# A change to a kernel

A Trainium2 kernel in Tile. Each change is traced through the code before it is run; then its result is given, and at the end why.

## The inputs

From the reference program:

~~~python
D_MODEL = 1024
BATCH = 1
SEQ = 4096
DEPTH = 1
A_DK = 128
A_DV = 128
A_HEADS = D_MODEL // (2 * A_DV)
CONV_K = 4
B_DK = 128
B_DV = 128
B_HEADS = D_MODEL // (2 * B_DV)
ROPE_BASE = 10000.0
CHUNK = 64
N_GROUPS = 8
EXPERTS_PER_GROUP = 8
N_EXPERTS = N_GROUPS * EXPERTS_PER_GROUP
TOP_K = 2
D_EXPERT = 256
EPS = 1e-6
A_QK = A_HEADS * A_DK
A_V = A_HEADS * A_DV
A_CONV = 2 * A_QK + A_V
B_QK = B_HEADS * B_DK
B_V = B_HEADS * B_DV
D_MIX = A_V + B_V
IN_SIZES = (A_QK, A_QK, A_V, A_V, A_HEADS, A_HEADS, B_QK, B_QK, B_V, B_V)
D_IN = sum(IN_SIZES)
kernel_name = "hybrid_deltanet_retention_hmoe"
_drawn_inputs = setup_inputs
def setup_inputs(seed: int = 0) -> dict:
    key = jax.random.key(seed)
    ks = jax.random.split(key, 20)
    f32 = jnp.float32
    def nrm(k, shape, scale):
        return jax.random.normal(k, shape, f32) * scale
    def gain(k, shape):
        return 1.0 + 0.02 * jax.random.normal(k, shape, f32)
    x = nrm(ks[0], (BATCH, SEQ, D_MODEL), 1.0)
    attn_norm = gain(ks[1], (DEPTH, D_MODEL))
    w_in = nrm(ks[2], (DEPTH, D_MODEL, D_IN), D_MODEL ** -0.5)
    conv_a = nrm(ks[3], (DEPTH, CONV_K, A_CONV), CONV_K ** -0.5)
    a_log = jnp.log(jax.random.uniform(ks[4], (DEPTH, A_HEADS), f32, 1.0, 16.0))
    dt = jnp.exp(jax.random.uniform(ks[5], (DEPTH, A_HEADS), f32, math.log(1e-3), math.log(1e-1)))
    dt_bias = dt + jnp.log(-jnp.expm1(-dt))
    norm_a = gain(ks[6], (DEPTH, A_DV))
    norm_b = gain(ks[7], (DEPTH, B_V))
    w_out = nrm(ks[8], (DEPTH, D_MIX, D_MODEL), D_MIX ** -0.5)
    ffn_norm = gain(ks[9], (DEPTH, D_MODEL))
    w_router_group = nrm(ks[10], (DEPTH, D_MODEL, N_GROUPS), D_MODEL ** -0.5)
    w_router_expert = nrm(ks[11], (DEPTH, D_MODEL, N_EXPERTS), D_MODEL ** -0.5)
    w_gate = nrm(ks[12], (DEPTH, N_EXPERTS, D_MODEL, D_EXPERT), D_MODEL ** -0.5)
    w_up = nrm(ks[13], (DEPTH, N_EXPERTS, D_MODEL, D_EXPERT), D_MODEL ** -0.5)
    w_down = nrm(ks[14], (DEPTH, N_EXPERTS, D_EXPERT, D_MODEL), D_EXPERT ** -0.5)
    final_norm = gain(ks[15], (D_MODEL,))
    return {"x": x, "attn_norm": attn_norm, "w_in": w_in, "conv_a": conv_a,
            "a_log": a_log, "dt_bias": dt_bias, "norm_a": norm_a, "norm_b": norm_b,
            "w_out": w_out, "ffn_norm": ffn_norm, "w_router_group": w_router_group,
            "w_router_expert": w_router_expert, "w_gate": w_gate, "w_up": w_up,
            "w_down": w_down, "final_norm": final_norm}
def setup_inputs(seed=0):
    import zlib
    import numpy as np
    out = dict(_drawn_inputs(seed))
    spreads = {}
    factors = {'norm_a': 14.963, 'norm_b': 15.061, 'final_norm': 8.196, 'ffn_norm': 5.98}
    for name, (base, spread) in spreads.items():
        noise = np.random.default_rng([zlib.crc32(name.encode()), seed]).standard_normal(out[name].shape)
        drawn = base * np.exp(spread * noise) if base else spread * noise
        out[name] = jnp.asarray(drawn.astype(out[name].dtype))
    for name, factor in factors.items():
        out[name] = (out[name] * factor).astype(out[name].dtype)
    return out
~~~

## The kernel

This version passes the check below. Parts that the changes do not touch are left out, as marked.

~~~python
import math
from contextlib import ExitStack
import numpy as np
import concourse.bass as bass
import concourse.tile as tile
from concourse import mybir
F32 = mybir.dt.float32
F32R = mybir.dt.float32r
BF = mybir.dt.bfloat16
I32 = mybir.dt.int32
AF = mybir.ActivationFunctionType
OP = mybir.AluOpType
PSUM = bass.MemoryType.PSUM
DRAM = bass.MemoryType.DRAM
P = 128
D = 1024
KC = D // P
T = 512
# ... lines 19 to 24 left out
NEXP, NGRP, EPG, DE = 64, 8, 8, 256
LEVELS = (1, 2, 4, 8, 16, 32, 64)
C_ID, C_UT, C_ONE, C_NEG = 0, 128, 256, 384
# ... lines 28 to 31 left out
C_N = C_CB + 512
def constants(S):
    i = np.arange(P)
    J, I = np.meshgrid(i, i, indexing="ij")
# ... lines 36 to 48 left out
    pos = np.arange(S, dtype=np.float32)
# ... lines 50 to 54 left out
def rows(ap, off, pat):
    return bass.AP(tensor=ap.tensor, offset=ap.offset + off, ap=pat)
def mixer(tc, x, attn_norm, w_in, conv_a, a_log, dt_bias, norm_a, norm_b, cst, rope, mixed):
    nc = tc.nc
    S = x.shape[-2]
    DIN = w_in.shape[-1]
    with ExitStack() as ctx:
        cp = ctx.enter_context(tc.tile_pool(name="c", bufs=1))
        wp = ctx.enter_context(tc.tile_pool(name="w", bufs=2))
        xp = ctx.enter_context(tc.tile_pool(name="x", bufs=2))
        hp = ctx.enter_context(tc.tile_pool(name="h", bufs=1))
        gp = ctx.enter_context(tc.tile_pool(name="g", bufs=2))
        sp = ctx.enter_context(tc.tile_pool(name="s", bufs=2))
        pacc = ctx.enter_context(tc.tile_pool(name="pa", bufs=2, space=PSUM))
        ptr = ctx.enter_context(tc.tile_pool(name="pt", bufs=2, space=PSUM))
        psm = ctx.enter_context(tc.tile_pool(name="ps", bufs=4, space=PSUM))
        C = cp.tile([P, C_N], F32, name="cst")
        nc.sync.dma_start(C, cst)
        ident = C[:, C_ID:C_ID + P]
# ... lines 74 to 80 left out
        pp = ptr.tile([P, 512], F32, name="tr")
# ... lines 82 to 104 left out
        def load_w(c0, n):
            wh = wp.tile([P, KC, 264], F32R, name="wh")
            wl = wp.tile([P, KC, 264], F32R, name="wl")
            for k in range(KC):
                if k % 4 == 0:
                    raw = wp.tile([P, 4, 264], F32, name="wraw")
                    nc.sync.dma_start(raw[:, :, :n], rows(w_in, c0 + k * P * DIN, [[DIN, P], [P * DIN, 4], [1, n]]))
                sc = pcol[:, 48 + k:49 + k]
# ... lines 113 to 134 left out
        def silu_gate(a, nrm, n):
            th = gp.tile([P, 256], F32, name="th", bufs=1)
# ... lines 137 to 141 left out
        def norm_out(po, e, gs, t0, col):
            ss = sp.tile([P, 2], F32, name="ss", bufs=4)
            jk = sp.tile([P, P], BF, name="jk", bufs=2)
# ... lines 145 to 153 left out
        for sb in range(S // T):
            t0 = sb * T
            st = sp.tile([P, 8], F32, name="st")
# ... lines 157 to 165 left out
                    tr = ptr.tile([P, 4, P], F32, name="tr")
# ... lines 167 to 242 left out
def gdn_pair(tc, sb, pr, co, gs, qkv, vt, L):
    nc = tc.nc
    sp, gp, ptr, psm, ex, Sa = L["sp"], L["gp"], L["ptr"], L["psm"], L["ex"], L["Sa"]
    ident, neg, C, norm_out = L["ident"], L["neg"], L["C"], L["norm_out"]
    BETA, GC, NEGC, EGC, DEC, ELAST = range(6)
    t0 = sb * T
    col = lambda w, c, h: co[:, w, 4 * c + h:4 * c + h + 1]
# ... lines 250 to 254 left out
    jk = sp.tile([P, P], BF, name="jk", bufs=2)
    for i, h in enumerate(hs):
        tr = ptr.tile([P, NT, P], F32, name="tr")
# ... lines 258 to 262 left out
        tr = ptr.tile([P, NT, P], F32, name="tr")
# ... lines 264 to 276 left out
    at, qd, am = [], [], []
    for i, h in enumerate(hs):
        tr = ptr.tile([P, NT, P], F32, name="tr")
# ... lines 280 to 283 left out
        tr = ptr.tile([P, NT, P], F32, name="tr")
# ... lines 285 to 293 left out
        a_ = gp.tile([P, NT, P], F32, name="at")
# ... lines 295 to 308 left out
    X, U = [None, None], [None, None]
    idb = ident[:, None, :].to_broadcast([P, NT, P])
    for li, m in enumerate(LEVELS):
        lv = C[:, C_LV + li * P:C_LV + li * P + P][:, None, :].to_broadcast([P, NT, P])
        mts = []
        for i in range(2):
            mt = gp.tile([P, NT, P], F32, name="mt", bufs=2)
            nc.gpsimd.tensor_tensor(mt, at[i], lv, op=OP.mult)
            mts.append(mt)
        for i in range(2):
# ... lines 319 to 321 left out
                tr = ptr.tile([P, NT, P], F32, name="tr")
                for c in range(NT):
                    nc.tensor.transpose(tr[:, c], u[:, c], ident)
                xx = gp.tile([P, NT, P], F32, name="X")
# ... lines 326 to 331 left out
            ws = gp.tile([P, NT, P], F32, name="ws")
# ... lines 333 to 366 left out
def ret_pair(tc, sb, pr, L):
    nc = tc.nc
    sp, gp, ptr, psm, Sb = L["sp"], L["gp"], L["ptr"], L["psm"], L["Sb"]
    ident, utri, C, norm_out = L["ident"], L["utri"], L["C"], L["norm_out"]
# ... lines 371 to 376 left out
    for c0 in (QB, KB):
        w = load_w(c0 + 256 * pr, 256)
        for i in range(NT):
            a = proj_n(w, i, 256)[:, :256].rearrange("p (h s d) -> p h s d", h=2, s=2)
            b = sp.tile([P, 2, 2, 64], F32, name="rb")
# ... lines 382 to 384 left out
            nc.vector.tensor_tensor(o.rearrange("p h s d -> p (h s) d"), a.rearrange("p h s d -> p (h s) d"),
                                    cos[:, None, :].to_broadcast([P, 4, 64]), op=OP.mult)
            for s in range(2):
                nc.vector.tensor_tensor(b[:, :, s], a[:, :, 1 - s], sin[:, s:s + 1].to_broadcast([P, 2, 64]), op=OP.mult)
            nc.gpsimd.tensor_tensor(o.rearrange("p h s d -> p (h s d)"), o.rearrange("p h s d -> p (h s d)"),
                                    b.rearrange("p h s d -> p (h s d)"), op=OP.add)
            qk.append(o.rearrange("p h s d -> p h (s d)"))
    vs = []
    w = load_w(VB + 256 * pr, 256)
    for i in range(NT):
        a = proj_n(w, i, 256)
        v = gp.tile([P, 2, P], F32, name="rv", bufs=5)
        for j, h in enumerate(hs):
            nc.scalar.activation(v[:, j], a[:, j * P:j * P + P], AF.Copy, scale=C[:, C_CV + h:C_CV + h + 1])
        vs.append(v)
    w = load_w(GB + 256 * pr, 256)
    gs = []
    for i in range(NT):
        a = proj_n(w, i, 256)
        gs.append(silu_gate(a, nrow[:, 128 + 256 * pr:384 + 256 * pr].rearrange("p (a b) -> p a b", a=1), 1))
    for c in range(NT):
        q, k = qk[c], qk[NT + c]
        tr = ptr.tile([P, 4, P], F32, name="tr")
        for j in range(2):
            nc.tensor.transpose(tr[:, j], q[:, j], ident)
            nc.tensor.transpose(tr[:, 2 + j], k[:, j], ident)
        qkt = gp.tile([P, 4, P], F32, name="qkt")
        nc.scalar.activation(qkt, tr, AF.Copy)
# ... lines 413 to 415 left out
        am = gp.tile([P, 2, P], F32, name="ram")
        nc.vector.tensor_tensor(am, pA, utri[:, None, :].to_broadcast([P, 2, P]), op=OP.mult)
        po = psm.tile([P, 2, P], F32, name="sm")
        for j, h in enumerate(hs):
            nc.tensor.matmul(po[:, j], qkt[:, j], Sb[:, h], start=True, stop=False)
            nc.tensor.matmul(po[:, j], am[:, j], vs[c][:, j], start=False, stop=True)
        pS = psm.tile([P, 2, P], F32, name="sm")
        for j, h in enumerate(hs):
            nc.tensor.matmul(pS[:, j], k[:, j], vs[c][:, j], start=True, stop=True)
        s = Sb[:, hs[0]:hs[0] + 2]
        nc.vector.tensor_tensor(s, pS, s, op=OP.add)
# ... lines 427 to 439 stand in the diff
    c = np.zeros((P, C2_N), np.float32)
    c[:64, C2_LT:C2_LT + 64] = i[None, :64] < i[:64, None]
    c[:, C2_I64:C2_I64 + 64] = i[None, :64]
    c[:, C2_TH:C2_TH + 32] = 128.0 * i[None, :32]
    c[:, C2_REV:C2_REV + 8] = 8.0 - i[None, :8]
    c[:, C2_P] = i
# ... lines 446 to 453 stand in the diff
        self.hi, self.lo = hi, lo
def mm3(nc, out, pairs):
    n = len(pairs)
    for i, (a, b) in enumerate(pairs):
        nc.tensor.matmul(out, a.hi, b.hi, start=(i == 0), stop=False)
        nc.tensor.matmul(out, a.hi, b.lo, start=False, stop=False)
        nc.tensor.matmul(out, a.lo, b.hi, start=False, stop=(i == n - 1))
def post(tc, x, mixed, w_out, ffn_norm, wrg, wre, cst2, x1, tab, perm, info, out):
    nc = tc.nc
    S = x.shape[-2]
    with ExitStack() as ctx:
        cp = ctx.enter_context(tc.tile_pool(name="c1", bufs=1))
        wp = ctx.enter_context(tc.tile_pool(name="w1", bufs=2))
        ap = ctx.enter_context(tc.tile_pool(name="a1", bufs=2))
        sp = ctx.enter_context(tc.tile_pool(name="s1", bufs=2))
        pacc = ctx.enter_context(tc.tile_pool(name="pa1", bufs=3, space=PSUM))
        ptr = ctx.enter_context(tc.tile_pool(name="pt1", bufs=3, space=PSUM))
        psm = ctx.enter_context(tc.tile_pool(name="ps1", bufs=2, space=PSUM))
        C = cp.tile([P, C2_N], F32, name="cst2")
        nc.sync.dma_start(C, cst2)
        ident = C[:, C2_ID:C2_ID + P]
        usb = cp.tile([P, P], BF, name="usb")
        nc.vector.tensor_copy(usb, C[:, C2_US:C2_US + P])
        oneb = cp.tile([P, P], BF, name="oneb")
        nc.vector.tensor_copy(oneb, C[:, C2_ONE:C2_ONE + P])
        ex = cp.tile([P, 8], F32, name="ex")
        nc.gpsimd.memset(ex, -0.5)
        zt = cp.tile([P, 512], F32, name="zt")
        nc.gpsimd.memset(zt, 0.0)
        n = NEXP * (S + P) * 8 // (P * 512)
        nc.sync.dma_start(bass.AP(tensor=tab.tensor, offset=tab.offset, ap=[[n * 512, P], [512, n], [1, 512]]),
                                  zt[:, None, :].to_broadcast([P, n, 512]))
        n = S * D // (P * 512)
        nc.sync.dma_start(bass.AP(tensor=out.tensor, offset=out.offset, ap=[[n * 512, P], [512, n], [1, 512]]),
                          zt[:, None, :].to_broadcast([P, n, 512]))
        prow = cp.tile([8, P], F32, name="prow1")
        nc.sync.dma_start(prow, rows(ffn_norm, 0, [[P, 8], [1, P]]))
        pc = cp.tile([P, 8], F32, name="pcol1")
        pp = ptr.tile([P, 4, P], F32, name="tr")
        nc.tensor.transpose(pp[:, 0, :8], prow, ident[:8, :8])
        nc.vector.tensor_copy(pc, pp[:, 0, :8])
        wrr = cp.tile([P, KC, 72], F32, name="wrr")
        nc.sync.dma_start(wrr[:, :, 0:8], rows(wrg, 0, [[8, P], [P * 8, KC], [1, 8]]))
        nc.sync.dma_start(wrr[:, :, 8:72], rows(wre, 0, [[64, P], [P * 64, KC], [1, 64]]))
        wr = Split(cp.tile([P, KC, 72], F32R, name="wrh"), cp.tile([P, KC, 72], F32R, name="wrl"))
        for k in range(KC):
            nc.vector.tensor_scalar(wrr[:, k], wrr[:, k], pc[:, k:k + 1], None, op0=OP.mult)
        nc.scalar.activation(wr.hi, wrr, AF.Copy)
        nc.vector.tensor_tensor(wr.lo, wrr, wr.hi.bitcast(F32), op=OP.subtract)
        wo = Split(cp.tile([P, KC, D], F32R, name="woh"), cp.tile([P, KC, D], F32R, name="wol"))
        for k in range(KC):
            raw = wp.tile([P, D], F32, name="wraw1", bufs=3)
# ... lines 506 to 515 left out
                tr = ptr.tile([P, 4, P], F32, name="tr")
# ... lines 517 to 522 left out
        for sb in range(S // T):
            t0 = sb * T
            rst = sp.tile([P, 8], F32, name="rst")
            xT = Split(ap.tile([P, KC, T], F32R, name="xh", bufs=1), ap.tile([P, KC, T], F32R, name="xl", bufs=1))
# ... lines 527 to 549 left out
            tr = ptr.tile([P, 4, P], F32, name="tr")
            for i in range(NT):
                nc.tensor.transpose(tr[:, i, :72], lt[:, i * P:i * P + P], ident[:72, :72])
            L = sp.tile([P, NT, 72], F32, name="L")
# ... lines 554 to 556 left out
            def t4(n=None):
                cnt[0] += 1
                return sp.tile([P, NT] if n is None else [P, NT, n], F32, name=f"r{cnt[0]}")
# ... lines 560 to 577 left out
            gl = L[:, :, 0:8]
            gmx, gk, goh = first_max(gl)
# ... lines 580 to 604 left out
            for oh in (oh1, oh2):
                o = sp.tile([P, NT, 8, 8], BF, name=f"OH{len(OH)}")
                nc.vector.tensor_tensor(o, goh[:, :, :, None].to_broadcast([P, NT, 8, 8]),
                                        oh[:, :, None, :].to_broadcast([P, NT, 8, 8]), op=OP.mult)
                OH.append(o.rearrange("p t g e -> p t (g e)"))
            ob = sp.tile([P, NT, 64], BF, name="ob")
# ... lines 611 to 617 left out
            pos = [t4(), t4()]
            for o, q in zip(OH, pos):
                tm = t4(64)
                nc.vector.tensor_tensor(tm, pf, o, op=OP.mult)
                nc.vector.tensor_reduce(q, tm, axis=AX, op=OP.add)
            osum = sp.tile([P, 64], F32, name="osum")
            nc.vector.tensor_reduce(osum, ob.rearrange("p t e -> p e t"), axis=AX, op=OP.add)
            nc.vector.tensor_add(oaf, oaf, osum)
            nc.vector.tensor_copy(oacc, oaf)
            R = sp.tile([P, 2, NT, 8], F32, name="R")
            nc.gpsimd.iota(R[:, 0, :, 0], pattern=[[P, NT]], base=t0, channel_multiplier=1,
                           allow_small_or_imprecise_dtypes=True)
            nc.gpsimd.iota(R[:, 1, :, 0], pattern=[[P, NT]], base=t0, channel_multiplier=1,
                           allow_small_or_imprecise_dtypes=True)
            nc.gpsimd.memset(R[:, :, :, 5:6], 1.0)
            nc.gpsimd.memset(R[:, :, :, 6:8], 0.0)
            di = sp.tile([P, 2, NT], I32, name="di")
            for j in range(2):
                nc.vector.tensor_copy(R[:, j, :, 1], E[1 - j])
                nc.vector.tensor_copy(R[:, j, :, 2], pos[1 - j])
                nc.vector.tensor_copy(R[:, j, :, 3], (w1, w2)[j])
                nc.vector.tensor_copy(R[:, j, :, 4], rst[:, 4:8])
                nc.vector.scalar_tensor_tensor(di[:, j], E[j], float(S + P), pos[j], op0=OP.mult, op1=OP.add)
            for j in range(2):
                for i in range(NT):
                    st = nc.gpsimd.indirect_dma_start(
                        out=tab, out_offset=bass.IndirectOffsetOnAxis(ap=di[:, j, i:i + 1], axis=0),
                        in_=R[:, j, i], in_offset=None)
                    for o in scat:
                        tc.declare_no_dep(st.ins, o.ins, reason="rows of other slots")
                    scat.append(st)
        cn = psm.tile([P, NT, 64], F32, name="pf")
        nc.tensor.matmul(cn[:, 0], oneb, oacc, start=True, stop=True)
        nc.tensor.matmul(cn[:64, 1, 0:2], oacc, oneb[:, 0:2], start=True, stop=True)
        cr = sp.tile([P, 64], F32, name="cr")
        nc.vector.tensor_copy(cr, cn[:, 0])
        q = sp.tile([64, 16], F32, name="q")
# ... lines 655 to 666 stand in the diff
        nc.vector.scalar_tensor_tensor(jk, oh, 1.0, C[:64, C2_CAP:C2_CAP + 64], op0=OP.mult, op1=OP.mult,
                                       accum_out=cc(4))
        nc.vector.scalar_tensor_tensor(cc(11), cc(4), 1.0 / 1024, cc(3), op0=OP.mult, op1=OP.add)
        pr = psm.tile([P, NT, 64], F32, name="pf")
        nc.tensor.matmul(pr[:, 0], C[:64, C2_P:C2_P + 1].to_broadcast([64, P]), oh, start=True, stop=True)
        nc.tensor.matmul(pr[:, 1], cc(11).to_broadcast([64, P]), ident[:64, :64], start=True, stop=True)
        pi = sp.tile([1, 64], I32, name="pi")
        nc.vector.tensor_copy(pi, pr[:1, 0])
        nc.sync.dma_start(perm, pi)
        rk = sp.tile([P, 64], F32, name="rk")
        nc.vector.tensor_copy(rk, pr[:, 1])
        nc.sync.dma_start(info[:, 0:64], rk)
        nc.vector.tensor_tensor(cc(5), cc(0), cc(4), op=OP.subtract)
        nc.vector.scalar_tensor_tensor(jk[:, :32], C[:64, C2_TH:C2_TH + 32], cc(5), C[:64, C2_ONE:C2_ONE + 32],
                                       op0=OP.is_lt, op1=OP.mult, accum_out=cc(6))
        pm = psm.tile([P, NT, 64], F32, name="pf")
        nc.tensor.matmul(pm[:64, 0, 0:2], C[:64, C2_US:C2_US + 64], cc(6).to_broadcast([64, 2]), start=True, stop=True)
        nc.tensor.matmul(pm[:, 0, 2:4], C[:64, C2_ONE:C2_ONE + P], cc(6).to_broadcast([64, 2]), start=True, stop=True)
        nc.vector.tensor_copy(cc(7), pm[:64, 0, 0:1])
        nc.vector.tensor_add(cc(8), cc(7), cc(6))
        io = sp.tile([64, 3, NOV], F32, name="io")
        nc.gpsimd.iota(io[:, 0], pattern=[[1, NOV]], base=0, channel_multiplier=0, allow_small_or_imprecise_dtypes=True)
        nc.vector.tensor_scalar(io[:, 1], io[:, 0], cc(7), None, op0=OP.is_ge)
        nc.vector.scalar_tensor_tensor(io[:, 1], io[:, 0], cc(8), io[:, 1], op0=OP.is_lt, op1=OP.mult)
        nc.vector.tensor_scalar(io[:, 2], io[:, 0], 128.0, cc(4), op0=OP.mult, op1=OP.add)
        nc.vector.tensor_scalar(cc(9), cc(7), 128.0, None, op0=OP.mult)
        nc.vector.tensor_scalar(io[:, 2], io[:, 2], cc(9), None, op0=OP.subtract)
        nc.vector.tensor_mul(io[:, 2], io[:, 2], io[:, 1])
        po = psm.tile([P, NT, 64], F32, name="pf")
        pof = po.rearrange("p a b -> p (a b)")
        nc.tensor.matmul(pof[:, 0:NOV], C[:64, C2_P:C2_P + 1].to_broadcast([64, P]), io[:, 1], start=True, stop=True)
        nc.tensor.matmul(pof[:, NOV:2 * NOV], C[:64, C2_ONE:C2_ONE + P], io[:, 2], start=True, stop=True)
        ov = sp.tile([P, 2 * NOV + 1], F32, name="ov")
        nc.vector.tensor_copy(ov[:, :2 * NOV], pof)
        nc.vector.tensor_copy(ov[:, 2 * NOV:], pm[:, 0, 2:3])
        nc.sync.dma_start(info[:, 64:64 + 2 * NOV + 1], ov)
def moe(tc, ffn_norm, w_gate, w_up, w_down, final_norm, cst2, x1, tab, perm, info, out):
    nc = tc.nc
    S = out.shape[-2]
# ... lines 706 to 720 stand in the diff
        nc.sync.dma_start(inf, info)
        C = cp.tile([P, C2_N], F32, name="cst2m")
        nc.sync.dma_start(C, cst2)
        ident = C[:, C2_ID:C2_ID + P]
        i64 = C[:, C2_I64:C2_I64 + 64]
        prow = cp.tile([8, P], F32, name="prow2")
        nc.sync.dma_start(prow, rows(ffn_norm, 0, [[P, 8], [1, P]]))
        pc = cp.tile([P, 8], F32, name="pcol2")
        pp = ptr.tile([P, 4, P], F32, name="tr")
        nc.tensor.transpose(pp[:, 0, :8], prow, ident[:8, :8])
        nc.vector.tensor_copy(pc, pp[:, 0, :8])
        fn = cp.tile([P, D], F32, name="fn")
        nc.sync.dma_start(fn, rows(final_norm, 0, [[0, P], [1, D]]))
        nc.vector.tensor_scalar(fn, fn, -1.0, None, op0=OP.add)
        ex = cp.tile([P, 1], F32, name="ex2")
        nc.gpsimd.memset(ex, -0.5)
# ... lines 737 to 751 stand in the diff
                        nc.sync.dma_start(raw[:, :, s * DE:s * DE + DE], src)
# ... lines 753 to 777 stand in the diff
            v = lambda i: f[:, i, :n]
            w = lambda i: M[:, :, i]
            lk = sp.tile([P, 12, 64], F32, name="lk", bufs=1)[:, :n]
            nc.vector.tensor_tensor(lk, i64[:, None, :].to_broadcast([P, n, 64]),
                                    w(1)[:, :, None].to_broadcast([P, n, 64]), op=OP.is_equal)
            nc.vector.tensor_tensor(lk, lk, rk[:, None, :].to_broadcast([P, n, 64]), op=OP.mult)
            nc.vector.tensor_reduce(v(0), lk, axis=mybir.AxisListType.X, op=OP.add)
            nc.vector.tensor_copy(ix[:, 2, :n], v(0))
            nc.vector.tensor_copy(v(5), ix[:, 2, :n])
            nc.vector.tensor_tensor(v(0), v(0), v(5), op=OP.subtract)
            nc.vector.scalar_tensor_tensor(v(1), v(0), 1024.0, w(2), op0=OP.mult, op1=OP.is_le)
            if loop:
                nc.vector.tensor_scalar(v(2), w(1), 100.0, 1000.0, op0=OP.mult, op1=OP.add)
                nc.vector.tensor_mul(v(1), v(1), v(2))
            else:
                nc.vector.tensor_scalar(v(1), v(1), 1000.0, None, op0=OP.mult)
            nc.vector.tensor_add(v(0), v(5), v(1))
            sec = v(SEC)
            nc.vector.tensor_tensor(sec, v(0), selfkey, op=OP.is_lt)
            nc.vector.tensor_mul(sec, sec, w(5))
            for j, m in ((0, w(5)), (1, sec)):
                nc.vector.scalar_tensor_tensor(v(5), m, -BIG, w(0), op0=OP.mult, op1=OP.add)
                nc.vector.tensor_scalar(ix[:, j, :n], v(5), BIG, None, op0=OP.add)
            nc.vector.tensor_scalar(v(HR), w(4), 0.5, None, op0=OP.mult)
            nc.vector.tensor_tensor(v(CW), v(HR), w(4), op=OP.mult)
            nc.vector.tensor_mul(v(CW), v(CW), w(3))
            return f, ix
        done = []
# ... lines 806 to 814 stand in the diff
                return bass.IndirectOffsetOnAxis(ap=self.ix[:self.R, i, self.n:self.n + 1], axis=0)
# ... lines 816 to 831 stand in the diff
                a, th = self.a, ap.tile([P, DE], F32, name="th2")
                nc.scalar.activation(th, a[:, :DE], AF.Tanh, scale=self.col(HR))
# ... lines 834 to 872 stand in the diff
        def table(i0):
# ... lines 874 to 932 stand in the diff
            o = nc.sync.value_load(ovi[0:1, bass.ds(j + NOV, 1)], min_val=0, max_val=S - 1)
            M = sp.tile([P, 12, 8], F32, name="M")
            nc.sync.dma_start(M[:, 0], tab[bass.ds(e * TS + o, P), :])
            sk = sp.tile([P, 2], F32, name="sk")
            nc.sync.dma_start(sk[:, 0:1], info[:, bass.ds(j + 64, 1)])
# ... lines 938 to 952 stand in the diff
    with tc.tile_pool(name="dr", bufs=1, space=DRAM) as dp:
        mixed = mixed_in if mixed_in is not None else dp.tile([S, D], F32, name="mixed")
        x1 = dp.tile([S, D], F32, name="x1")
        tab = dp.tile([NEXP * (S + P), 8], F32, name="tab")
        perm = dp.tile([1, 64], I32, name="perm")
        info = dp.tile([P, 64 + 2 * NOV + 1], F32, name="info")
        if parts & 1:
            mixer(tc, x, attn_norm, w_in, conv_a, a_log, dt_bias, norm_a, norm_b, cst, rope, mixed)
        if parts & 2:
            post(tc, x, mixed, w_out, ffn_norm, wrg, wre, cst2, x1, tab, perm, info, out)
        if parts & 4:
            moe(tc, ffn_norm, w_gate, w_up, w_down, final_norm, cst2, x1, tab, perm, info, out)
_INS = ["x", "attn_norm", "w_in", "conv_a", "a_log", "dt_bias", "norm_a", "norm_b", "w_out", "ffn_norm",
        "w_router_group", "w_router_expert", "w_gate", "w_up", "w_down", "final_norm"]
def kernel(**inputs):
    import concourse.bacc as bacc
    from concourse.bass_utils import run_bass_kernel_spmd
    arrays = {n: np.ascontiguousarray(inputs[n]) for n in _INS}
    S = arrays["x"].shape[1]
    arrays["cst"], arrays["rope"] = constants(S)
# ... lines 973 to 977 left out
    out = nc.dram_tensor("out_0_dram", (1, S, D), F32, kind="ExternalOutput").ap()
# ... lines 979 to 982 left out
~~~

## The check

Each version is built for the chip and then run in the instruction-level simulator with its race detector on. The run must end, and the outputs must be finite and agree with the reference within bounds. A version can fail by a data race, a semaphore race, a deadlock, NaN or inf, wrong values, a read of memory that it has not written, or a refusal by the build. The simulator fills memory that was never written with NaN and refuses most reads of bytes that still belong to an earlier tile. Tile gives a tile its slot at its first write; tiles of one tag take their slots in the order in which the code first writes them, while other ready work may be reordered; a deadlock over slots is found when the kernel is built.

## Change 1, to the kernel above

~~~diff
--- before.py
+++ after.py
@@ -427,13 +427,15 @@
         cb = C[:, C_CB + hs[0] * P:C_CB + hs[0] * P + 256].rearrange("p (a b) -> p a b", a=2)
         nc.gpsimd.tensor_tensor(s, s, cb, op=OP.mult)
         norm_out(po, C[:, C_EF + hs[0]:C_EF + hs[0] + 2], gs[c], t0 + c * P, 512 + 256 * pr)
-C2_LT, C2_I64, C2_TH, C2_REV, C2_P, C2_US, C2_ONE, C2_ID, C2_KEY, C2_CAP, C2_N = (
-    0, 64, 128, 160, 168, 169, 297, 425, 553, 649, 713)
-SHALF = 32
+C2_LT, C2_I64, C2_TH, C2_REV, C2_P, C2_US, C2_ONE, C2_ID, C2_KEY, C2_CAP, C2_G, C2_GL, C2_GG, C2_N = (
+    0, 64, 128, 160, 168, 169, 297, 425, 553, 649, 713, 721, 729, 793)
 NOV = 128
-CAPS = ([256] * 2 + [224] * 2 + [208] * 2 + [192] * 5 + [176] * 3 + [160] * 8 + [144] * 10
-        + [128] * 13 + [112] * 10 + [96] * 6 + [80] * 3)
-ORDER = [r for p in zip(range(SHALF), range(SHALF, NEXP)) for r in p]
+HALF = NEXP // 2
+CAPS = [256, 224, 224, 208, 192, 192, 176, 176, 176, 160, 160, 160, 144, 144, 144, 144,
+        128, 128, 128, 128, 128, 128, 128, 128, 112, 112, 112, 112, 112, 112, 96, 80]
+NDBL = sum(c > P for c in CAPS)
+ORDER = ([r for k in range(NDBL) for r in (k, NDBL + k)] + [r for k in range(NDBL) for r in (NDBL + k, k)])
+assert 2 * NDBL == HALF
 def constants2():
     i = np.arange(P)
     J, I = np.meshgrid(i, i, indexing="ij")
@@ -446,8 +448,12 @@
     c[:, C2_US:C2_US + P] = I > J
     c[:, C2_ONE:C2_ONE + P] = 1.0
     c[:, C2_ID:C2_ID + P] = I == J
-    c[:, C2_KEY:C2_KEY + 96] = [i for i, r in enumerate(ORDER) for _ in range(2 if r < SHALF else 1)]
+    c[:, C2_KEY:C2_KEY + 96] = [i for i, r in enumerate(ORDER) for _ in range(2 if r < NDBL else 1)]
     c[:, C2_CAP:C2_CAP + 64] = [CAPS[r] for r in ORDER]
+    g = np.arange(8)
+    c[:, C2_G:C2_G + 8] = i[:, None] // 8 == g
+    c[:, C2_GL:C2_GL + 8] = g < i[:, None] // 8
+    c[:, C2_GG:C2_GG + 64] = (g[None, :] < g[:, None]).ravel()
     return c
 class Split:
     def __init__(self, hi, lo):
@@ -655,12 +661,29 @@
         cc = lambda i: q[:, i:i + 1]
         nc.vector.tensor_copy(cc(0), cn[:64, 1, 0:1])
         jk = sp.tile([64, 64], F32, name="jk1")
-        nc.vector.scalar_tensor_tensor(jk, cr[:64], cc(0), C[:64, C2_ONE:C2_ONE + 64], op0=OP.is_gt, op1=OP.mult,
-                                       accum_out=cc(1))
-        nc.vector.scalar_tensor_tensor(jk, cr[:64], cc(0), C[:64, C2_LT:C2_LT + 64], op0=OP.is_equal, op1=OP.mult,
-                                       accum_out=cc(2))
-        nc.vector.tensor_add(cc(3), cc(1), cc(2))
-        nc.vector.tensor_scalar(cc(10), cc(3), SHALF - 0.5, -(NEXP - 1.0), op0=OP.is_gt, op1=OP.mult)
+        gr = sp.tile([64, 4, 8], F32, name="gr")
+        gi = sp.tile([64, 8], I32, name="gi")
+        gt, gk, gh = gr[:, 0], gr[:, 1], gr[:, 2]
+        nc.vector.tensor_reduce(gt, cr[:64].rearrange("p (g e) -> p g e", g=8), axis=mybir.AxisListType.X, op=OP.add)
+        gq = sp.tile([64, 2, 8, 8], F32, name="gq")
+        row = gt[:, None, :].to_broadcast([64, 8, 8])
+        col = gt[:, :, None].to_broadcast([64, 8, 8])
+        nc.vector.tensor_tensor(gq[:, 0], row, col, op=OP.is_gt)
+        nc.vector.tensor_tensor(gq[:, 1], row, col, op=OP.is_equal)
+        nc.vector.tensor_tensor(gq[:, 1], gq[:, 1], C[:64, C2_GG:C2_GG + 64].rearrange("p (a b) -> p a b", a=8), op=OP.mult)
+        nc.vector.tensor_tensor(gq[:, 0], gq[:, 0], gq[:, 1], op=OP.add)
+        nc.vector.tensor_reduce(gk, gq[:, 0], axis=mybir.AxisListType.X, op=OP.add)
+        nc.vector.tensor_scalar(gi, gk, 0.5, -0.25, op0=OP.mult, op1=OP.add)
+        nc.vector.tensor_copy(gh, gi)
+        nc.vector.scalar_tensor_tensor(gk, gh, -2.0, gk, op0=OP.mult, op1=OP.add)
+        nc.vector.scalar_tensor_tensor(gt, gk, 1.0, C[:64, C2_G:C2_G + 8], op0=OP.mult, op1=OP.mult, accum_out=cc(12))
+        nc.vector.scalar_tensor_tensor(jk, cr[:64], cc(0), C[:64, C2_LT:C2_LT + 64], op0=OP.is_equal, op1=OP.mult)
+        nc.vector.scalar_tensor_tensor(jk, cr[:64], cc(0), jk, op0=OP.is_gt, op1=OP.add)
+        nc.vector.scalar_tensor_tensor(jk.rearrange("p (g e) -> p g e", g=8), gk[:, :, None].to_broadcast([64, 8, 8]),
+                                       cc(12), jk.rearrange("p (g e) -> p g e", g=8), op0=OP.is_equal, op1=OP.mult,
+                                       accum_out=cc(3))
+        nc.vector.tensor_scalar(cc(10), cc(3), NDBL - 0.5, -float(NEXP), op0=OP.is_gt, op1=OP.mult)
+        nc.vector.scalar_tensor_tensor(cc(10), cc(10), HALF + 1.0, cc(12), op0=OP.add, op1=OP.mult)
         nc.vector.scalar_tensor_tensor(cc(3), cc(3), 2.0, cc(10), op0=OP.mult, op1=OP.add)
         oh = sp.tile([64, 64], F32, name="oh")
         nc.vector.tensor_scalar(oh, C[:64, C2_I64:C2_I64 + 64], cc(3), None, op0=OP.is_equal)
@@ -706,15 +729,15 @@
     TS = S + P
     orow = bass.AP(tensor=out.tensor, offset=out.offset, ap=[[D, S], [1, D]])
     BIG = 16384.0
+    NX = 5
     with ExitStack() as ctx:
         cp = ctx.enter_context(tc.tile_pool(name="c2", bufs=1))
         wp = ctx.enter_context(tc.tile_pool(name="w2", bufs=2))
         ap = ctx.enter_context(tc.tile_pool(name="a2", bufs=2))
         sp = ctx.enter_context(tc.tile_pool(name="s2", bufs=2))
         pacc = ctx.enter_context(tc.tile_pool(name="pa2", bufs=2, space=PSUM))
-        py = ctx.enter_context(tc.tile_pool(name="py2", bufs=4, space=PSUM))
-        ptr = ctx.enter_context(tc.tile_pool(name="pt2", bufs=2, space=PSUM))
-        ctx.enter_context(tc.manual_schedule(engines={mybir.EngineType.SP}))
+        py = ctx.enter_context(tc.tile_pool(name="py2", bufs=3, space=PSUM))
+        ptr = ctx.enter_context(tc.tile_pool(name="pt2", bufs=3, space=PSUM))
         pm = cp.tile([1, 64], I32, name="pm")
         nc.sync.dma_start(pm, perm)
         inf = cp.tile([P, 64 + 2 * NOV + 1], F32, name="inf")
@@ -737,15 +760,15 @@
         rk = inf[:, 0:64]
         ovi = cp.tile([1, 2 * NOV + 1], I32, name="ovi")
         nc.vector.tensor_copy(ovi, inf[:1, 64:])
-        xgs = [cp.tile([P, D], F32, name=f"xg{i}") for i in range(5)]
+        xgs = [cp.tile([P, D], F32, name=f"xg{i}") for i in range(NX)]
         for t in xgs:
             nc.gpsimd.memset(t, 0.0)
         def expert(e):
             return nc.sync.value_load(e, min_val=0, max_val=NEXP - 1)
-        def weights(e):
-            ws, steps = [], []
+        def load(e):
+            ws, steps = [None] * 3, []
             for j in range(3):
-                raw = wp.tile([P, 4, T], F32, name="raw", bufs=5)
+                raw = wp.tile([P, 4, T], F32, name="raw", bufs=4)
                 if j < 2:
                     for s, w in ((0, w_gate), (1, w_up)):
                         src = w[0, bass.ds(e, 1), j * T:j * T + T, :].rearrange("a (k p) d -> p (a k) d", p=P)
@@ -753,25 +776,29 @@
                 else:
                     raw = raw.rearrange("p (a b) d -> p a (b d)", a=2)
                     nc.sync.dma_start(raw, w_down[0, bass.ds(e, 1)].rearrange("a (k p) d -> p (a k) d", p=P))
-                shp = [P, 4, T] if j < 2 else [P, 2, D]
-                w = Split(wp.tile(shp, F32R, name="wh2", bufs=6), wp.tile(shp, F32R, name="wl2", bufs=6))
-                ws.append(w)
-                def gu(w, raw, k, sc):
+                def make(j):
+                    if ws[j] is None:
+                        if j < 2:
+                            ws[j] = Split(wp.tile([P, 4, T], F32R, name="wh2", bufs=5),
+                                          wp.tile([P, 4, T], F32R, name="wl2", bufs=5))
+                        else:
+                            ws[j] = Split(wp.tile([P, 2, D], F32R, name="dh2", bufs=2),
+                                          wp.tile([P, 2, D], F32R, name="dl2", bufs=2))
+                    return ws[j]
+                def gu(raw, j, k):
+                    w = make(j)
+                    sc = pc[:, 4 * j + k:4 * j + k + 1]
                     nc.scalar.activation(w.hi[:, k], raw[:, k], AF.Copy, scale=sc)
                     nc.vector.scalar_tensor_tensor(w.lo[:, k], raw[:, k], sc, w.hi[:, k].bitcast(F32),
                                                    op0=OP.mult, op1=OP.subtract)
-                def dn(w, raw, k):
+                def dn(raw, j, k):
+                    w = make(j)
                     nc.scalar.activation(w.hi[:, k], raw[:, k], AF.Copy)
                     nc.gpsimd.tensor_tensor(w.lo[:, k], raw[:, k], w.hi[:, k].bitcast(F32), op=OP.subtract)
-                if j < 2:
-                    for k in range(4):
-                        sc = pc[:, 4 * j + k:4 * j + k + 1]
-                        steps.append(lambda w=w, raw=raw, k=k, sc=sc: gu(w, raw, k, sc))
-                else:
-                    for k in range(2):
-                        steps.append(lambda w=w, raw=raw, k=k: dn(w, raw, k))
+                for k in range(4 if j < 2 else 2):
+                    steps.append(lambda g=gu if j < 2 else dn, raw=raw, j=j, k=k: g(raw, j, k))
             return ws, steps
-        SEC, IVAL, HR, CW = 1, 2, 3, 4
+        SEC, HR, CW = 1, 3, 4
         def meta(M, n, selfkey, loop):
             f = sp.tile([P, 6, 12], F32, name="mf")
             ix = sp.tile([P, 3, 12], I32, name="mi")
@@ -806,9 +833,10 @@
         def free_of(ins, others, why):
             for o in others:
                 tc.declare_no_dep(ins, o, reason=why)
-        class Tile_:
+        class Rows:
             def __init__(self, ws, f, ix, n, xg, R, expert):
                 self.ws, self.f, self.ix, self.n, self.xg, self.R, self.expert = ws, f, ix, n, xg, R, expert
+                self.xT = None
             def col(self, i):
                 return self.f[:, i, self.n:self.n + 1]
             def idx(self, i):
@@ -816,16 +844,19 @@
             def gather(self):
                 nc.gpsimd.indirect_dma_start(out=self.xg[:self.R], out_offset=None, in_=x1, in_offset=self.idx(0),
                                              bounds_check=S - 1, oob_is_err=False)
+            def turn(self, q):
+                if q == 0:
+                    self.xT = Split(ap.tile([P, KC, P], F32R, name="gh"), ap.tile([P, KC, P], F32R, name="gl"))
+                xT = self.xT
+                tr = ptr.tile([P, 4, P], F32, name="tr")
+                for j in range(4):
+                    nc.tensor.transpose(tr[:, j], self.xg[:, (4 * q + j) * P:(4 * q + j + 1) * P], ident)
+                s = (slice(None), slice(4 * q, 4 * q + 4))
+                nc.scalar.activation(xT.hi[s], tr, AF.Copy)
+                nc.vector.tensor_tensor(xT.lo[s], tr, xT.hi[s].bitcast(F32), op=OP.subtract)
             def up(self):
-                xT = Split(ap.tile([P, KC, P], F32R, name="gh"), ap.tile([P, KC, P], F32R, name="gl"))
-                for q in range(2):
-                    tr = ptr.tile([P, 4, P], F32, name="tr")
-                    for j in range(4):
-                        nc.tensor.transpose(tr[:, j], self.xg[:, (4 * q + j) * P:(4 * q + j + 1) * P], ident)
-                    s = (slice(None), slice(4 * q, 4 * q + 4))
-                    nc.scalar.activation(xT.hi[s], tr, AF.Copy)
-                    nc.vector.tensor_tensor(xT.lo[s], tr, xT.hi[s].bitcast(F32), op=OP.subtract)
                 self.a = a = pacc.tile([P, T], F32, name="acc")
+                xT = self.xT
                 mm3(nc, a, [(Split(xT.hi[:, k], xT.lo[:, k]),
                              Split(self.ws[k // 4].hi[:, k % 4], self.ws[k // 4].lo[:, k % 4])) for k in range(KC)])
             def silu(self):
@@ -834,39 +865,52 @@
                 nc.vector.scalar_tensor_tensor(th, th, 1.0, a[:, :DE], op0=OP.add, op1=OP.mult)
                 nc.vector.scalar_tensor_tensor(th, a[:, DE:], self.col(CW), th, op0=OP.mult, op1=OP.mult)
                 self.th = th
-            def down(self):
+            def turn_h(self):
                 tr = ptr.tile([P, 4, P], F32, name="tr")
                 for j in range(2):
                     nc.tensor.transpose(tr[:, j], self.th[:, j * P:j * P + P], ident)
-                hT = Split(ap.tile([P, 2, P], F32R, name="hth"), ap.tile([P, 2, P], F32R, name="htl"))
+                self.hT = hT = Split(ap.tile([P, 2, P], F32R, name="hth"), ap.tile([P, 2, P], F32R, name="htl"))
                 nc.scalar.activation(hT.hi, tr[:, :2], AF.Copy)
                 nc.vector.tensor_tensor(hT.lo, tr[:, :2], hT.hi.bitcast(F32), op=OP.subtract)
-                ws = self.ws
-                gy = nc.gpsimd.indirect_dma_start(out=self.xg[:self.R], out_offset=None, in_=orow,
-                                                  in_offset=self.idx(1), bounds_check=S - 1, oob_is_err=False)
-                free_of(gy.ins, [so for e, _, so in done if e == self.expert], "an expert's tokens are distinct")
-                self.gy = gy.ins
+            def down(self):
+                w, hT = self.ws[2], self.hT
+                self.y = []
                 for h in range(2):
                     y = py.tile([P, T], F32, name="y")
                     s = slice(h * T, h * T + T)
-                    mm3(nc, y, [(Split(hT.hi[:, k], hT.lo[:, k]), Split(ws[2].hi[:, k, s], ws[2].lo[:, k, s]))
+                    mm3(nc, y, [(Split(hT.hi[:, k], hT.lo[:, k]), Split(w.hi[:, k, s], w.lo[:, k, s]))
                                 for k in range(2)])
-                    nc.vector.tensor_tensor(self.xg[:, s], y, self.xg[:, s], op=OP.add)
-            def finish(self):
-                xg = self.xg
-                ss = sp.tile([P, 2], F32, name="ss2", bufs=4)
-                g = ap.tile([P, D], F32, name="g", bufs=2)
-                nc.scalar.activation(g, xg, AF.Square, accum_out=ss[:, 0:1])
+                    self.y.append(y)
+            def gather_y(self):
+                gy = nc.gpsimd.indirect_dma_start(out=self.xg[:self.R], out_offset=None, in_=orow,
+                                                  in_offset=self.idx(1), bounds_check=S - 1, oob_is_err=False)
+                free_of(gy.ins, [so for e, _, so in done if e >= self.expert - 1],
+                        "neighbours in the order share no token")
+                self.gy = gy.ins
+            def add(self):
+                for h in range(2):
+                    s = slice(h * T, h * T + T)
+                    nc.vector.tensor_tensor(self.xg[:, s], self.y[h], self.xg[:, s], op=OP.add)
+            def square(self):
+                self.ss = sp.tile([P, 2], F32, name="ss2", bufs=4)
+                j = ap.tile([P, D], BF, name="jx2", bufs=1)
+                nc.scalar.activation(j, self.xg, AF.Square, accum_out=self.ss[:, 0:1])
+            def rms(self):
+                ss = self.ss
                 nc.vector.tensor_scalar(ss[:, 0:1], ss[:, 0:1], 1.0 / D, EPS, op0=OP.mult, op1=OP.add)
                 nc.gpsimd.tensor_tensor(ss[:, 1:2], ss[:, 0:1], ex, op=OP.pow)
+            def gain(self):
+                self.g = ap.tile([P, D], F32, name="g", bufs=1)
+                nc.scalar.activation(self.g, fn, AF.Copy, scale=self.col(SEC), bias=1.0)
+            def norm(self):
+                ss = self.ss
                 nc.vector.tensor_scalar(ss[:, 1:2], ss[:, 1:2], -1.0, self.col(SEC), op0=OP.add, op1=OP.mult)
                 nc.vector.tensor_scalar(ss[:, 1:2], ss[:, 1:2], 1.0, None, op0=OP.add)
-                g = ap.tile([P, D], F32, name="g", bufs=2)
-                nc.scalar.activation(g, fn, AF.Copy, scale=self.col(SEC), bias=1.0)
-                nc.vector.scalar_tensor_tensor(xg, xg, ss[:, 1:2], g, op0=OP.mult, op1=OP.mult)
-                so = nc.gpsimd.indirect_dma_start(out=orow, out_offset=self.idx(0), in_=xg[:self.R], in_offset=None,
-                                                  bounds_check=S - 1, oob_is_err=False)
-                free_of(so.ins, [i for _, a, b in done for i in (a, b)], "rows of other tokens, or gathered above")
+                nc.vector.scalar_tensor_tensor(self.xg, self.xg, ss[:, 1:2], self.g, op0=OP.mult, op1=OP.mult)
+            def scatter(self):
+                so = nc.gpsimd.indirect_dma_start(out=orow, out_offset=self.idx(0), in_=self.xg[:self.R],
+                                                  in_offset=None, bounds_check=S - 1, oob_is_err=False)
+                free_of(so.ins, [i for _, a, b in done for i in (a, b)], "rows of other tokens, or gathered before")
                 done.append((self.expert, self.gy, so.ins))
         G = 8
         tabe = tab.rearrange("(e s) w -> e s w", e=NEXP)
@@ -874,59 +918,110 @@
             M = sp.tile([P, 12, 8], F32, name="M")
             n = 0
             for i in range(i0, i0 + G):
-                k = 2 if ORDER[i] < SHALF else 1
+                k = 2 if ORDER[i] < NDBL else 1
                 e = expert(pm[0:1, i:i + 1])
                 src = tabe[bass.ds(e, 1), 0:k * P, :].rearrange("e (s p) w -> p (e s) w", p=P)
                 nc.sync.dma_start(M[:, n:n + k], src)
                 n += k
             key = C[:, C2_KEY + i0 * 3 // 2:C2_KEY + i0 * 3 // 2 + 12]
-            return meta(M, 12, key, False)
-        nxt = table(0)
-        ws, steps = weights(expert(pm[0:1, 0:1]))
-        tiles, sched = [], []
+            return lambda: meta(M, 12, key, False)
+        plan, last = [], []
         for i in range(NEXP):
             R = CAPS[ORDER[i]]
             while R > 0:
-                sched.append((i, min(R, P)))
+                plan.append((i, min(R, P)))
                 R -= P
-        n0, todo = 0, steps
-        def pieces(k):
-            for st in todo[:k]:
-                st()
-            del todo[:k]
-        def build(t):
-            nonlocal ws, todo, nxt, n0, per
-            i, R = sched[t]
-            if t == 0 or sched[t - 1][0] != i:
-                pieces(len(todo))
-                build.cur = ws
-                if i % G == 0:
-                    build.f, build.ix = nxt
-                    n0 = t
-                if i + 1 < NEXP:
-                    ws, todo = weights(expert(pm[0:1, i + 1:i + 2]))
-                if i % G == 2 and i + G - 2 < NEXP:
-                    nxt = table(i - 2 + G)
-                per = 10 // (4 * ((CAPS[ORDER[i]] + P - 1) // P)) + 1
-            x = Tile_(build.cur, build.f, build.ix, t - n0, xgs[t % len(xgs)], R, i)
-            x.gather()
-            tiles.append(x)
-        per = 3
-        build(0)
-        for t in range(len(sched) + 1):
-            if t < len(sched):
-                tiles[t].up()
-                pieces(per)
-            if t:
-                tiles[t - 1].silu()
-                pieces(per)
-            if t + 1 < len(sched):
-                build(t + 1)
-            if t:
-                tiles[t - 1].down()
-                pieces(per)
-                tiles[t - 1].finish()
-                pieces(per)
+            last.append(len(plan) - 1)
+        N = len(plan)
+        nst, upto = 10, []
+        for t in range(N + 1):
+            want = nst + (nst * NEXP * t) // N + min(4, t)
+            n = upto[-1] if upto else 0
+            while n < min(want, nst * NEXP):
+                e, k = divmod(n, nst)
+                if k < 8:
+                    o = 2 * e + k // 4 - 5
+                    ok = o < 0 or last[o // 2] + 1 <= t
+                else:
+                    ok = e < 2 or last[e - 2] + 2 <= t
+                if not ok:
+                    break
+                n += 1
+            upto.append(n)
+        for t, (i, _) in enumerate(plan):
+            assert upto[t] >= nst * i + 8 and (t + 1 > N or upto[t + 1] >= nst * i + nst), (t, i, upto[t])
+        with tc.manual_schedule():
+            ex_w, steps, pos = [], [], 0
+            tb = {0: table(0)()}
+            def loads(e):
+                if e < NEXP:
+                    w, st = load(expert(pm[0:1, e:e + 1]))
+                    ex_w.append(w)
+                    steps.extend(st)
+            def split(n):
+                nonlocal pos
+                n = min(n, len(steps))
+                while pos < n:
+                    steps[pos]()
+                    pos += 1
+            X = []
+            def new(t):
+                if t < N:
+                    i, R = plan[t]
+                    f, ix = tb[t // 12]
+                    X.append(Rows(ex_w[i], f, ix, t % 12, xgs[t % NX], R, i))
+                    X[t].gather()
+            loads(0)
+            loads(1)
+            new(0)
+            new(1)
+            split(upto[0])
+            X[0].turn(0)
+            X[0].turn(1)
+            for t in range(N + 3):
+                p, q = (X[t - 1] if 0 <= t - 1 < N else None), (X[t - 2] if 0 <= t - 2 < N else None)
+                c = X[t] if t < N else None
+                if c and (t == 0 or plan[t - 1][0] != plan[t][0]):
+                    loads(plan[t][0] + 2)
+                mt = None
+                if t % 12 == 5 and t + 7 < N:
+                    mt = table((t + 7) * 2 // 3)
+                if t + 2 < N:
+                    if (t + 2) % 12 == 0:
+                        tb[(t + 2) // 12] = tbn()
+                    new(t + 2)
+                if mt:
+                    tbn = mt
+                todo = upto[min(t + 1, N)] - pos
+                base = pos
+                if c:
+                    c.up()
+                if q:
+                    q.add()
+                if p:
+                    p.silu()
+                if q:
+                    q.square()
+                split(base + todo // 4)
+                if q:
+                    q.rms()
+                    q.gain()
+                split(base + todo // 2)
+                if p:
+                    p.gather_y()
+                if q:
+                    q.norm()
+                split(base + todo * 3 // 4)
+                if q:
+                    q.scatter()
+                split(base + todo)
+                if p:
+                    p.turn_h()
+                if t + 1 < N:
+                    X[t + 1].turn(0)
+                    X[t + 1].turn(1)
+                if p:
+                    p.down()
         K = nc.values_load(ovi[0:1, 2 * NOV:2 * NOV + 1], min_val=0, max_val=NOV)
         with tc.For_i(0, K, 1) as j:
             e = expert(ovi[0:1, bass.ds(j, 1)])
@@ -938,15 +1033,24 @@
             nc.vector.tensor_scalar(sk[:, 1:2], sk[:, 0:1], 100.0, 1000.0, op0=OP.mult, op1=OP.add)
             f, ix = meta(M[:, :1], 1, sk[:, 1:2], True)
             done.clear()
-            ws, steps = weights(e)
-            for st in steps:
-                st()
-            x = Tile_(ws, f, ix, 0, xgs[0], P, -1)
+            ws, st = load(e)
+            for s in st:
+                s()
+            x = Rows(ws, f, ix, 0, xgs[0], P, NEXP + 2)
             x.gather()
+            x.turn(0)
+            x.turn(1)
             x.up()
             x.silu()
+            x.turn_h()
             x.down()
-            x.finish()
+            x.gather_y()
+            x.add()
+            x.square()
+            x.rms()
+            x.gain()
+            x.norm()
+            x.scatter()
 def body(tc, x, attn_norm, w_in, conv_a, a_log, dt_bias, norm_a, norm_b, w_out, ffn_norm, wrg, wre,
          w_gate, w_up, w_down, final_norm, cst, rope, cst2, out, parts=7, mixed_in=None):
     S = x.shape[-2]
~~~

### Trace

1. The diff, hunk by hunk:
   - Constants: `CAPS` becomes a 32-entry list, with new `NDBL` and `ORDER`. `C2_G`, `C2_GL`, `C2_GG` are added and `C2_N` goes from 713 to 793.
   - `constants2`: the KEY fill uses `NDBL`, and three blocks are filled.
   - `post`: ranking is redone with `gr`, `gi`, `gq`, `cc(12)`, giving `cc(3)` as the position.
   - `moe` pools: `py` goes 4 to 3 and `ptr` 2 to 3. The SP-only manual schedule is dropped.
   - `load`: `raw` goes 5 to 4 slots, `wh2`/`wl2` 6 to 5, and `dh2`/`dl2` are new with 2. Tiles are made lazily.
   - `Rows`: the stages are split up, with `jx2` new and `g` at 1 slot.
   - Main loop: a Python pipeline with `plan`, `last`, `upto`, inside `tc.manual_schedule()`.
   - Overflow loop: the same stages called in sequence.

2. Constants. `CAPS` counts 1+2+1+2+3+3+4 = 16 entries above 128, then 8+6+1+1 = 16, total 32. `NDBL` is 16 and the assert holds. `ORDER` has 32+32 entries, each rank of 0..31 twice. KEY receives 32*2+32 = 96 values. Any 8 positions hold 4 doubles and 4 singles, so 12 columns, matching `i0 * 3 // 2`. 721+8 = 729 and 729+64 = 793 agree with the offsets.

3. Does the ranking produce `ORDER`? `gk` is a group rank 0..7. `0.5*gk-0.25` gives -0.25, 0.25, 0.75, 1.25, and a rounded conversion gives 0, 0, 1, 1. `gh * -2 + gk` is then the parity, and `cc(12)` is the row's own parity. `cc(3)` counts larger experts of the same parity, 0..31. Parity 0 gives position 2r. Parity 1 gives 2r+33 for r<16 and 2r-64+33 = 2r-31 for r>=16. So r=16 gives 1, r=31 gives 31, r=0 gives 33, r=15 gives 63. This is a permutation. Position 33 expects rank 0, and `ORDER[33]` is 0. Closed.

4. Is "neighbours in the order share no token" true? Neighbouring positions have opposite parity and thus different groups. `goh` is one group multiplied with both `oh1` and `oh2`, so a token's two experts share a group. Closed by those lines.

5. PSUM: 2+3+3 = 8 banks. Two `y` tiles of X[t-1] are written at the end of iteration t and read by `q.add()` in iteration t+1 before the next `down`. Three slots suffice. `acc` of t is freed by `silu` in t+1, before `up` at t+2. Closed.

6. SBUF in `moe`, bytes per partition, small tiles padded to 32:
   - `raw` 32768, `wh2`+`wl2` 81920, `dh2`+`dl2` 32768: 147456.
   - `xg` 20480, `fn` 4096, `gh`+`gl` 16384: 188416.
   - `hth`+`htl` 4096, `th2` 2048, `g` 4096, `jx2` 2048: 200704.
   - `cst2m` 3200, `inf` 1312, `ovi` 1056, `lk` 3072: 209344.
   - `mf` 576, `mi` 320, `M` 768, `ss2` 128, `sk` 64, `prow2` 512, `pcol2` 32, `pm` 256, `ex2` 32: 212032.
   The Trainium skill's SBUF page leaves about 208 KiB after the descriptor scratch. The sum fits by about 800 bytes; a small hidden reservation could matter, but none is shown.

7. `xg` reuse. `new(t + 2)` gathers into slot (t+2)%5, last held by X[t-3]. That tile was scattered in iteration t-1 as `q`, earlier in program order. Closed.

8. `upto`, first trips. `plan` starts (0,128),(0,128),(1,128),(2,128),(2,96), so `last[0]` = 1 and `last[1]` = 2. Each pair makes three row tiles, so N = 96. `want` is 10 at 0, 10+6+1 = 17 at 1, 10+13+2 = 25 at 2, 10+20+3 = 33 at 3. At index 2, n=24 is e=2, k=4, o=0, and `last[0] + 1 <= 2` holds, so `upto[2]` = 25.
   At index 3, n=28 is e=2, k=8, testing `last[e - 2] + 2 <= t`: 1+2 <= 3 is true. n=28 and 29 pass. n=30..32 are e=3 with o=1, whose expert is 0, and pass. `upto[3]` = 33.

9. Where are those steps issued? In loop iteration t, `todo = upto[min(t + 1, N)] - pos`. So 25..32 are issued in iteration 2, with base 25 and todo 8. The splits go to 27, 29, 31 and 33. Step 28, `dn` for expert 2 with k=0, is issued in `split(base + todo // 2)`.

10. Are the gate/up steps safe under this indexing? Their test gives last <= t, and `c.up()` of that row tile precedes every split of iteration t. Step 24 falls in iteration 1, where `up` of X[1] is issued first. The slot is freed without anything later. Closed.

11. Are the down steps safe? Their test at index t+1 gives last+1 <= t. X[last] is `p` in iteration last+1, and `p.down()` is the final call there. In iteration 2, `p` is X[1], a row tile of expert 0, so its reads of `self.ws[2]` come after all four splits. Step 28 calls `make(2)`, the third tile of tag `dh2` with `bufs=2`, and writes it by `nc.scalar.activation(w.hi[:, k], raw[:, k], AF.Copy)`. The slots hold experts 0 and 1. Expert 0's is still to be read by X[1]'s `down`; expert 1's is not read until X[2]'s `down` in iteration 3. Neither is free.

12. Can the wait be satisfied? The release depends on all accessors, including the later matmuls `mm3(nc, y, ...)` of X[1]. Those need `hT.hi`, written by `nc.scalar.activation(hT.hi, tr[:, :2], AF.Copy)` in `p.turn_h()`, issued on ScalarE after step 28. The Trainium skill's PSUM page states that ScalarE's queue is strict FIFO. The old code limited the manual schedule to `engines={mybir.EngineType.SP}`; the new `tc.manual_schedule()` names no engine and encloses all this, so the written order holds on ScalarE. The chain closes:
   - the ScalarE `dn` of expert 2 waits for expert 0's `dh2`;
   - expert 0's `dh2` waits for X[1]'s down matmuls on TensorE;
   - those wait for the ScalarE copy `hT.hi`;
   - that copy stands behind the `dn`.

13. Is it an accident of the first trips? For e=2m in the first half, `last[2m-2]` = 3m-2. At index 3m-1 `want` is 20m+7, short of step 20m+8. At index 3m it is 20m+14 and the test 3m <= 3m holds. So the step goes out in iteration 3m-1, the one whose last call is that expert's final `down`. It recurs. The assert after the `upto` loop checks only that steps are early enough, not that they are too early.

14. Could the `raw` slots stall first? Six raw loads for experts 0 and 1 use four slots, so SP waits on raw 0, which `split(upto[0])` frees with steps 0..9. The table asked for at t=5 sits behind expert 5's loads and is used at t=10, when `upto[10]` = 10+66+4 = 80 steps exist. That queue drains.

15. Ranking. The circular wait of steps 11 and 12 is fixed by the printed order in iteration 2 and needs no particular timing, so slot allocation at build should find it. The SBUF margin is narrow but positive, and ranking and dependency waivers hold. What stays open is how the builder treats a manual schedule with no engines named; if ScalarE could be reordered, the turn copy could pass the weight copy. The forecast is a deadlock over the `dh2` slots.

Verdict before the run: it deadlocks (chance of passing: 8 in 100).

### Result

The version deadlocked.

~~~text
DeadlockException: Deadlock detected!
Tile dh2_32289 (needed by I-32291, InstActivation from kernel.py::796) is waiting for a slot of tag 'dh2' (without tag= or offset=, a tile's tag is its name) of pool 'w2' (bufs=2); all of that tag's slots are held by dh2_32030, dh2_32165.
Tile raw_32358 (needed by I-32359, InstDMACopy from kernel.py::775) is waiting for a slot of tag 'raw' (without tag= or offset=, a tile's tag is its name) of pool 'w2' (bufs=4); all of that tag's slots are held by raw_32067, raw_32234, raw_32237, raw_32240.
If the tiles on a line above must be live at the same time, raise bufs= for their tag or give some of them another tag.
  line 1083, in kernel: with tile.TileContext(nc) as tc:
~~~

## Trying a fix

Steps 11 and 12 name it: dh2_32289 is expert 2's, issued in iteration 2; dh2_32030 and dh2_32165 are experts 0's and 1's. The `raw` line follows from it: raw_32358 waits behind expert 2's unread raw_32067. The slip is `last[e - 2] + 2 <= t`, one index short.

~~~diff
--- before.py
+++ after.py
@@ -944,5 +944,5 @@
                     ok = o < 0 or last[o // 2] + 1 <= t
                 else:
-                    ok = e < 2 or last[e - 2] + 2 <= t
+                    ok = e < 2 or last[e - 2] + 3 <= t
                 if not ok:
                     break
~~~

Down steps now go out at least one iteration after the last `down` that reads the slot: `upto[3]` becomes 28 and `upto[4]` 38, so step 28 moves to iteration 3. The assert still holds, also at the two adjacent singles, positions 31 and 32. Slot counts and space stay as they were. A hidden fault in the narrow SBUF margin, the new ranking or the dependency waivers remains the main risk. Chance of passing: 72 in 100.

The patched version passed the check.

The run confirms the cause and the forecast: with the down steps one index later the deadlock is gone and the outputs agree with the reference; the patched version was not run on a chip. The patch cures the fault and gives up only the earlier issue of some weight copies: down copies, and gate/up copies, such as steps 30 to 32. Slot counts and the rest of the change stay. The assert after `upto` still checks only that steps are early enough.

## Why change 1 failed

The deciding rule comes from code and message: a slot request must not precede, in the fixed order, the last use that frees the slot when that use depends on work behind the request. Before the change only SP was held to the written order. A weight copy waiting for its slot did not have to keep a ready copy behind it from going first on ScalarE.

On a chip. The build stops while the instructions are being ordered, so no program exists and nothing reaches a chip.

The trace in hindsight. The trace's forecast was right, and steps 11 and 12 decided it by the cause that the message names. Step 13 is false at m=1: "At index 3m-1 `want` is 20m+7" gives 27 and "20m+14" gives 34, while `min(4, t)` makes them 25 and 33, as step 8 has; its conclusion holds. Step 12 relied on a guess that `tc.manual_schedule()` without engines fixes ScalarE's order, left open in step 15; the message agrees with it. Step 14 looked for a `raw` stall as a first cause and did not foresee that `raw` would be reported beside `dh2`. Step 6 doubted a margin of about 800 bytes; the patched version has the same tiles and slot counts and was built, so the space suffices. Step 2's "Any 8 positions" is too wide: positions 25 to 32 hold three doubles. The count holds for the groups of 8 that start at a multiple of 8, which are the only ones `table` reads.

To carry over. When a hand-ordered pipeline paces slot-taking steps by a formula, compare for each tag the iteration that issues the request with the one that issues the last read of the slot's holder, including their positions inside the iteration. An assert that steps come early enough does not show that they are late enough.
